# A change to a kernel

A Trainium2 kernel in Tile. Each change is traced through the code before it is run; then its result is given, and at the end why.

## The inputs

From the reference program:

~~~python
D_MODEL = 1024
BATCH = 1
SEQ = 512
DEPTH = 1
D_HEAD = 64
NSA_HEADS = 8
NSA_KV_HEADS = 2
NSA_GROUP = NSA_HEADS // NSA_KV_HEADS
D_NSA = NSA_HEADS * D_HEAD
D_KV = NSA_KV_HEADS * D_HEAD
N_BRANCH = 3
N_GATES = NSA_HEADS * N_BRANCH
CMP_BLOCK = 32
CMP_STRIDE = 16
CMP_HIDDEN = 256
SEL_BLOCK = 64
SEL_TOPK = 16
WINDOW = 512
Q_BLOCK = 64
GMLP_GROUPS = 8
GMLP_GROUP_DIM = 64
D_GMLP = GMLP_GROUPS * GMLP_GROUP_DIM
CHUNK = 128
D_MIX = D_NSA + D_GMLP
D_PROJ = D_NSA + 6 * D_KV + N_GATES + 2 * D_GMLP
SPLITS = (D_NSA, D_NSA + D_KV, D_NSA + 2 * D_KV, D_NSA + 3 * D_KV, D_NSA + 4 * D_KV, D_NSA + 5 * D_KV, D_NSA + 6 * D_KV, D_NSA + 6 * D_KV + N_GATES)
REL_BUCKETS = 32
REL_MAX_DIST = 128
D_FF = 2816
CONV_WIDTH = 3
EPS = 1e-6
NEG_INF = -1e30
FORCED_SCORE = 1e4
_first_inputs = first_inputs
_narrow_inputs = first_inputs
DEPTH_2 = 2
CHUNK_2 = 64
Q_BLOCK_2 = 128
ROPE_THETA = 10000.0
RMS_EPS = 1e-6
A_HEADS = D_MODEL // 128
A_HEAD_DIM = 64
IDX_HEADS = 8
def setup_inputs(seed=0):
    out = dict(first_inputs(seed))
    for name, value in second_inputs(seed + 1).items():
        if name != "x":
            out[name + "_2"] = value
    for name, value in third_inputs(seed + 2).items():
        if name != "x":
            out[name + "_3"] = value
    return out
def setup_inputs(seed=0):
    import zlib
    import numpy as np
    out = dict(_drawn_inputs(seed))
    spreads = {}
    factors = {'cmp_b1_k': 3.767, 'k_norm_cmp': 2.838}
    for name, (base, spread) in spreads.items():
        noise = np.random.default_rng([zlib.crc32(name.encode()), seed]).standard_normal(out[name].shape)
        drawn = base * np.exp(spread * noise) if base else spread * noise
        out[name] = jnp.asarray(drawn.astype(out[name].dtype))
    for name, factor in factors.items():
        out[name] = (out[name] * factor).astype(out[name].dtype)
    return out
~~~

## The kernel

This version passes the check below. Parts that the changes do not touch are left out, as marked.

~~~python
import math
from collections import deque
from contextlib import ExitStack
from functools import partial
import numpy as np
import concourse.bacc as bacc
import concourse.bass as bass
import concourse.tile as tile
from concourse import mybir
from concourse.bass_utils import run_bass_kernel_spmd
F32 = mybir.dt.float32
F32R = mybir.dt.float32r
# ... lines 13 to 17 left out
P = 128
T = 512
KT = 8
NT = 4
EPS = 1e-6
BIG = 1e30
FF = 22
# ... lines 25 to 32 left out
def colvec(v):
    return np.ascontiguousarray(np.asarray(v).reshape(-1, P).T)
class Pack:
    def __init__(self):
        self.parts, self.off, self.n = [], {}, 0
    def add(self, name, a):
        a = np.asarray(a, np.float32)
        self.off[name] = (self.n, a.shape[1])
        self.parts.append(a)
        self.n += a.shape[1]
    def array(self):
        return np.ascontiguousarray(np.concatenate(self.parts, axis=1))
def rel_buckets(dist):
    d = np.maximum(dist, 1).astype(np.float32)
    lb = 16 + (np.log(d / np.float32(16)) / np.float32(math.log(8.0)) * np.float32(16)).astype(np.int32)
    lb = np.clip(lb, 16, 31)
    return np.where(dist < 16, np.maximum(dist, 0), lb)
def prep(i):
    a = {}
    i = {k: np.asarray(v) for k, v in i.items()}
# ... lines 53 to 59 stand in the diff
    cst.add("blk2", blk2)
    cst.add("triu", np.triu(np.ones((P, P))))
    cst.add("tneg", np.where(np.triu(np.ones((P, P))) > 0, 0.0, -BIG))
    cst.add("ge31", (np.arange(P) >= 31).astype(np.float32)[:, None])
    dist = 511 - np.arange(640)
# ... lines 65 to 67 left out
    a["cst"] = cst.array()
# ... lines 69 to 72 left out
    kc, vc, ks, vs, kw, vw = (w[:, 512 + 128 * j : 640 + 128 * j] for j in range(6))
    gates = w[:, 1280:1304]
    u, v = w[:, 1304:1816], w[:, 1816:2328]
    a["b1_win"] = kpieces(np.concatenate([kc, vc, q, ks, kw, u], 1))
# ... lines 77 to 83 left out
    up = kpieces(wu).reshape(2, FF, P, 1024).transpose(1, 0, 2, 3)
# ... lines 85 to 93 left out
    for nm, src in (("gq", "q_norm"), ("gks", "k_norm_slc"), ("gkw", "k_norm_win"), ("gkc", "k_norm_cmp")):
        c.add(nm, np.tile(i[src][0], 2)[:, None])
    cw = i["conv_w"][0].reshape(3, 2, FF, P).transpose(3, 2, 1, 0).reshape(P, FF * 6)
# ... lines 97 to 109 left out
    sb = np.repeat(i["sgu_b"][0].reshape(4, 2, 1, P), 64, axis=2).transpose(1, 2, 0, 3).reshape(P, 512)
    a["b1_sgub"] = np.ascontiguousarray(sb)
    a["b1_c"], a["b1_d"], a["b1_e"] = c.array(), d.array(), e.array()
    for l in range(2):
        w = i["w_in_2"][l]
        qa, ka, va, iq, ik, iw, qb, kb, vb = np.split(w, np.cumsum([512, 512, 512, 256, 32, 8, 512, 512])[:8], axis=1)
        n = f"b2{l}_"
        a[n + "win"] = kpieces(np.concatenate([iq, ik, ik, ik, ik, qa, ka, qb, kb], 1))
# ... lines 118 to 121 left out
        up = np.stack([kpieces(i["w_gate_2"][l]), kpieces(i["w_up_2"][l])], 1)
        a[n + "wup"] = np.ascontiguousarray(up).reshape(2 * FF, P, 1024)
        a[n + "wdn"] = kpieces(i["w_down_2"][l])
    c2 = Pack()
    for l in range(2):
        c2.add(f"g_mix{l}", colvec(i["g_mix_2"][l]))
        c2.add(f"g_ffn{l}", colvec(i["g_ffn_2"][l]))
        c2.add(f"g_sub{l}", colvec(i["g_subln_2"][l]))
        lam = np.concatenate([i[f"lam_{s}_2"][l] for s in ("q1", "q2", "k1", "k2")])
        a[f"b2{l}_lam"] = np.ascontiguousarray(np.broadcast_to(lam, (P, 256)))
# ... lines 132 to 141 stand in the diff
        half = np.where(sw % dim < dim // 2, -1.0, 1.0).astype(np.float32)[:, None]
        a[f"b2_cos{dim}"] = np.ascontiguousarray(np.cos(ang)[sw % (dim // 2)])
        a[f"b2_sin{dim}"] = np.ascontiguousarray(np.sin(ang)[sw % (dim // 2)] * half)
    cm = np.zeros((P, T), np.float32)
    cm[:64, 448:] = BIG
    a["b2_cmask"] = cm
    w = i["w_in_3"][0]
    z, xbc, dt, qkv, gz, ga, gb, gs, gg = np.split(
# ... lines 150 to 155 left out
    up = kpieces(i["w_ffn_in_3"][0]).reshape(2, FF, P, 1024).transpose(1, 0, 2, 3)
    a["b3_wup"] = np.ascontiguousarray(up).reshape(2 * FF, P, 1024)
    a["b3_wdn"] = kpieces(i["w_ffn_down_3"][0])
    c3 = Pack()
    c3.add("g_mix", colvec(i["norm_mix_w_3"][0]))
    c3.add("g_ffn", colvec(i["norm_ffn_w_3"][0]))
    c3.add("g_out", colvec(i["final_norm_w_3"]))
    c3.add("cw", np.concatenate([i["gdn_conv_w_3"][0], i["ssm_conv_w_3"][0]], 1).reshape(4, 36, P).transpose(2, 1, 0).reshape(P, 144))
    c3.add("cb", colvec(i["ssm_conv_b_3"][0]))
    c3.add("d", colvec(np.repeat(i["ssm_d_3"][0], 64)))
    c3.add("nw_ssm", colvec(i["ssm_norm_w_3"][0]))
    c3.add("nw_gdn", colvec(i["gdn_norm_w_3"][0]))
# ... lines 168 to 174 stand in the diff
        self.tc, self.nc, self.aps, self.offs = tc, tc.nc, aps, offs
        self.ctx = ctx
        self.uid = 0
        self.sb = ctx.enter_context(tc.tile_pool(name="sb", bufs=1))
        self.ps = ctx.enter_context(tc.tile_pool(name="ps", bufs=1, space=PSUM))
        self.nsplit = 0
    def n(self, s):
        self.uid += 1
        return f"{s}_{self.uid}"
    def t(self, shape, tag=None, bufs=None, dt=F32, name="t"):
        nm = self.n(name)
        return self.sb.tile(shape, dt, name=nm, tag=tag or nm, bufs=bufs or 1)
    def make_slots(self, n):
        self.slots = deque(range(n))
        self.rings = {}
        self.owned = {}
    def t512(self, dt=F32, name="t"):
        k = self.slots.popleft()
        v = self.t([P, T], tag=f"slot{k}", dt=dt, name=name)
        self.owned[id(v)] = (v, k)
        return v
    def free(self, *items):
        for it in items:
            if isinstance(it, (list, tuple)):
                self.free(*it)
            elif it is not None:
# ... lines 201 to 209 stand in the diff
            if n:
                self.rings[kind] = deque(self.slots.popleft() for _ in range(n))
    def r512(self, kind, dt=F32):
        ring = self.rings[kind]
        ring.rotate(-1)
        return self.t([P, T], tag=f"slot{ring[-1]}", dt=dt, name=kind)
    def small(self, n, dt=F32, name="sm"):
        return self.t([P, n], tag=f"small{n}", bufs=8 if n <= 8 else 2, dt=dt, name=name)
    def banks(self, **kinds):
        self.bank = {k: deque(v) for k, v in kinds.items()}
    def pst(self, kind="mm", name="p"):
        ring = self.bank[kind]
        ring.rotate(-1)
        return self.ps.tile([P, T], F32, name=self.n(name), tag=f"bank{ring[-1]}", bufs=1)
    def load_t512(self, name):
        tl = self.t512(name=name)
        self.nc.sync.dma_start(tl, self.aps[name])
        return tl
    def load_pack(self, name, shared=None):
        ap = self.aps[name]
        if shared is not None:
            shared.append(self.t512(name="pack"))
            tl = shared[-1][:, : ap.shape[1]]
        else:
            tl = self.t([P, ap.shape[1]], tag="pack_" + name, name="pack")
        self.nc.sync.dma_start(tl, ap)
        return {k: tl[:, o : o + n] for k, (o, n) in self.offs[name].items()}
    def load_piece(self, ap):
        nc = self.nc
# ... lines 239 to 246 stand in the diff
    def split(self, src, name="s", tiles=None):
        hi = self.t512(F32R, name + "h") if tiles is None else tiles[0]
        lo = self.t512(F32R, name + "l") if tiles is None else tiles[1]
        self.nc.scalar.copy(hi, src)
        self.nc.vector.tensor_tensor(lo, src, hi.bitcast(F32), op=ALU.subtract)
        return hi, lo
    def lin_T(self, ap, xs, tag="mm", piece=None):
        nk = len(xs)
        out = self.pst(tag)
        k = 0
        while k < nk:
            c = min(8, nk - k)
            wh, wl = piece or self.load_piece(ap[:, k * P : (k + c) * P])
            for j in range(c):
                s = slice(j * P, (j + 1) * P)
                self.mm3(out, (wh[:, s], wl[:, s]), xs[k + j], k + j == 0, k + j == nk - 1)
            k += c
        return out
    def lin_tok(self, ap, n, xs, done):
        c = 1024 // n
        pieces = [self.load_piece(ap[:, k * n : min(k + c, KT) * n]) for k in range(0, KT, c)]
        mm = self.nc.tensor.matmul
        for tt in range(NT):
            ps = self.pst("mm")[:, :n]
            ts = slice(tt * P, (tt + 1) * P)
# ... lines 272 to 278 left out
    def scaled(self, o, scale, name):
        t = self.t512(F32R, name + "h"), self.t512(F32R, name + "l")
        self.norm_in(o, scale, *t)
        return t
    def mm3(self, out, w, x, start=True, stop=True):
        mm = self.nc.tensor.matmul
        mm(out, w[0], x[0], start=start, stop=False)
        mm(out, w[0], x[1], start=False, stop=False)
        mm(out, w[1], x[0], start=False, stop=stop)
    def scores(self, q, k, qt, masks, mx, sm):
# ... lines 289 to 295 left out
        tb = []
# ... lines 297 to 306 left out
    def turned(self, t, qt):
        nc = self.nc
        n = P * (qt + 1)
        pt = self.pst("tr", "tr")
        for kt in range(qt + 1):
            ks = slice(kt * P, (kt + 1) * P)
            nc.tensor.transpose(pt[:, ks], t[:, ks], self.C["ident"])
# ... lines 314 to 323 left out
        for _ in range(3):
# ... lines 325 to 327 left out
    def bcast_cols(self, col_of_tt, tag="at"):
        ps = self.pst(tag, "bc")
        for tt in range(NT):
            self.nc.tensor.matmul(ps[:, tt * P : (tt + 1) * P], col_of_tt(tt), self.C["ident"], start=True, stop=True)
        return ps
    def bcast_pairs(self, cols, tag="at"):
        e = self.tmp(name="bexp").rearrange("p (t h d) -> p t h d", t=NT, h=2)
        self.nc.vector.tensor_copy(e, cols.unsqueeze(3).to_broadcast([P, NT, 2, 64]))
        return self.bcast_cols(lambda tt: e[:, tt].rearrange("p h d -> p (h d)"), tag)
    def stat(self, scale=None, ways=1):
        return {"acc": [], "n": 0, "scale": scale, "ways": ways}
    def stat_add(self, st, k, src):
        nc = self.nc
        scale = 1.0 if st["scale"] is None else st["scale"][:, k : k + 1]
        accs, i = st["acc"], st["n"] % st["ways"]
        if len(accs) <= i:
            accs.append(self.t512(name="sqacc"))
            nc.scalar.activation(accs[i], src, AF.Square, scale=scale)
        else:
            sq = self.tmp(name="sq")
            nc.scalar.activation(sq, src, AF.Square, scale=scale)
            eng = nc.vector if i else nc.gpsimd
            eng.tensor_tensor(accs[i], accs[i], sq, op=ALU.add)
        st["n"] += 1
    def col_sums(self, *accs):
        ps = self.pst("at", "ss")
# ... lines 354 to 360 stand in the diff
    def stat_end(self, st):
        v = self.small(4)
        self.nc.vector.tensor_scalar(v, self.col_sums(*st["acc"]), 1.0 / 1024, EPS, op0=ALU.mult, op1=ALU.add)
        self.free(st["acc"])
        r = self.t([P, NT], tag="rcol", bufs=4, name="rcol")
        self.rsqrt(r, v)
        return r
    def bcast_row(self, r):
        pb = self.bcast_cols(lambda tt: r[:, tt : tt + 1].to_broadcast([P, P]))
        rbc = self.t512(name="rbc")
        self.nc.scalar.copy(rbc, pb)
        return rbc
    def norm_in(self, x, g, hi, lo):
        self.nc.scalar.activation(hi, x, AF.Copy, scale=g)
# ... lines 375 to 390 stand in the diff
        D = self.load_pack("b1_d", b1_late)
        D.update(self.load_pack("b1_e", b1_late))
        rcol = self.stat_end(st)
        rbc = self.bcast_row(rcol)
        def proj(m, piece=None):
            ps = self.lin_T(win[m], xg, piece=piece)
            o = self.t512(name=f"pr{m}")
            nc.vector.tensor_tensor(o, ps, rbc, op=ALU.mult)
            return o
        qk, pss = [], self.pst("qss", "qss")
        def proj_qk(m):
            qk.append(proj(2 + m))
            sq = self.tmp(name="qsq")
            nc.scalar.activation(sq, qk[m], AF.Square)
            for tt in range(NT):
                nc.tensor.matmul(
                    pss[:, tt * 12 + 2 * m : tt * 12 + 2 * m + 2], sq[:, tt * P : (tt + 1) * P], C["blk2"],
                    start=True, stop=True,
                )
        def windows(src, s):
# ... lines 411 to 422 left out
            return [self.split(b.rearrange("p j n -> p (j n)"), "blk") for b in blk]
        hts = []
        def hidden(blk, s):
            ps = self.pst("hd", "hid")
            w1 = self.aps["b1_cw1" + s]
            for c in range(4):
                w = self.load_piece(w1[:, c * 1024 : (c + 1) * 1024])
# ... lines 430 to 434 left out
            h = self.r512("cmp")[:64, :256]
            nc.vector.tensor_tensor(h, ps[:64, :256], D["b1" + s][:64], op=ALU.add)
            h2 = self.gelu2(h, self.r512("cmp")[:64, :256])
            pt = self.pst("hd", "hT")
            for j in range(2):
                nc.tensor.transpose(pt[:, j * 64 : (j + 1) * 64], h2[:, j * P : (j + 1) * P], C["ident"][:64, :64])
            hT = self.t512(name="hT")
            hts.append(hT)
# ... lines 443 to 449 stand in the diff
            proj_qk(m)
        hT = hidden(kblk, "k")
        w2 = D["w2k"].rearrange("p (j m) -> p j m", j=2)
        ps = self.pst("hd", "kcmp")
        for j in range(2):
            nc.tensor.matmul(ps[:, :64], w2[:, j], hT[:, j], start=j == 0, stop=j == 1)
        kcr = self.r512("cmp")[:, :64]
        nc.vector.tensor_copy(kcr, ps[:, :64])
# ... lines 458 to 464 stand in the diff
        rk = self.small(1)
        self.rsqrt(rk, vk)
        ps = self.pst("hd", "kcb")
        nc.tensor.matmul(ps[:, :64], rk[:64].to_broadcast([64, P]), C["ident"][:64, :64], start=True, stop=True)
        kcn = self.r512("cmp")[:, :64]
        nc.vector.scalar_tensor_tensor(kcn, kcr, B["gkc"], ps[:, :64], op0=ALU.mult, op1=ALU.mult)
        kc2 = self.split(kcn, tiles=[self.t([P, 64], dt=F32R, name="kcp") for _ in range(2)])
# ... lines 472 to 478 left out
        for g in range(2):
            hrep = self.r512("cmp")[:, :256].rearrange("p (j r n) -> p j r n", j=2, r=4)
            nc.vector.tensor_copy(hrep, hT[:, :, 32 * g : 32 * g + 32].unsqueeze(2).to_broadcast([P, 2, 4, 32]))
# ... lines 482 to 515 left out
        for h in range(8):
            rh = rd[h : h + 1, :]
            for j, (c0, n) in enumerate(((0, 512), (512, 128))):
# ... lines 519 to 522 left out
                row = self.r512("cmp")[:, :n]
# ... lines 524 to 536 left out
        for m in range(6):
            pb = self.bcast_pairs(r48.rearrange("p (t c) -> p t c", t=NT)[:, :, 2 * m : 2 * m + 2])
# ... lines 539 to 543 left out
        self.banks(mm=(0, 1, 2), at=(3, 4), hd=(5,), rel=(6, 7))
        for qt in range(NT):
            nv = 8 * qt + 7
            for g in range(2):
                ps = self.pst("rel", "sc")
                hs, ts, ns = slice(64 * g, 64 * g + 64), slice(qt * P, (qt + 1) * P), slice(32 * g, 32 * g + nv + 1)
# ... lines 550 to 555 left out
                mx = self.small(4)
# ... lines 557 to 562 left out
                sm = self.small(4)
                for r in range(4):
                    nc.scalar.activation(
                        pc[:, r, :nv], pc[:, r, :nv], AF.Exp, bias=mx[:, r : r + 1], scale=-1.0,
                        accum_out=sm[:, r : r + 1],
# ... lines 568 to 576 left out
                pt = self.pst("hd", "pcT")
                nc.tensor.transpose(pt[:, :P], pc.rearrange("p r n -> p (r n)"), C["ident"])
# ... lines 579 to 581 left out
        ss, g2 = self.small(4), []
# ... lines 583 to 595 left out
        for tt in range(NT):
# ... lines 597 to 631 left out
        mix = [None] * KT
        self.banks(mm=(0, 1), s=(2, 3, 4), tr=(5, 6), o=(7,), at=(2, 3, 4))
        self.set_ring(cmp=0, stile=6, pts=6)
        for r in range(4):
            O = self.pst("o", "O")
            for g in range(2):
                nc.tensor.matmul(O[64 * g : 64 * g + 64], vpad[:, g, r], pcT[g], start=True, stop=False)
            for br in range(2):
                for qt in range(NT):
                    N = P * (qt + 1)
                    mx, sm, f = self.small(2), self.small(2), self.small(2)
                    tb = self.scores(
# ... lines 644 to 648 left out
                    pts = []
# ... lines 650 to 652 left out
                    for kt in range(qt + 1):
                        for g in range(2):
                            nc.tensor.matmul(
                                O[64 * g : 64 * g + 64, qt * P : N],
                                vtok[kt][:, br * P + 64 * g : br * P + 64 * g + 64], pts[g][:, kt * P : (kt + 1) * P],
                                start=False, stop=br == 1 and qt == 3 and kt == 3,
                            )
            self.free(qs[r], strip[r], strip[4 + r])
            mix[r] = self.split(O, "o")
# ... lines 662 to 665 left out
            else:
                ms = ((0, 1, 2), (3, 4, 5), (6, 7))[r - 1]
                self.out_proj(x, self.aps["b1_wout"][:, :, 512:], mix[4:], None, [], ms)
        self.free(ks, pcT, vtk, vps, mix[4:])
        self.set_ring(stile=0, pts=0)
        mix = mix[:4]
        st = self.stat()
        hg = self.out_proj(x, self.aps["b1_wout"][:, :, :512], mix, B["g_ffn"], [st])
# ... lines 674 to 714 stand in the diff
        rbc = self.bcast_row(rcol)
        def table(name):
            t = self.t512(name="tab")
            nc.sync.dma_start(t, self.aps[name])
            nc.vector.tensor_tensor(t, t, rbc, op=ALU.mult)
# ... lines 720 to 727 stand in the diff
        def doneA(tt, ps):
            nc.vector.tensor_scalar(
                iw[:, tt], ps[:, :8], rcol[:, tt : tt + 1], 1.0 / 16, op0=ALU.mult, op1=ALU.mult
# ... lines 731 to 737 stand in the diff
            nc.vector.match_replace(sc, m8, sc, -3e38)
        for qt in range(1, NT):
            N = P * (qt + 1)
            sc = self.t512(name="isc")
            msl.append(sc)
            for h in range(8):
                hs = slice(32 * (h % 4), 32 * (h % 4) + 32)
                ps = self.pst("s", "is")
                self.mm3(ps[:, :N], [p[hs, qt * P : N] for p in idx[h // 4]], [p[hs, :N] for p in idx[2]])
                w = iw[:, qt, h : h + 1]
                if h == 0:
                    nc.vector.tensor_scalar(sc[:, :N], ps[:, :N], 0.0, w, op0=ALU.max, op1=ALU.mult)
                else:
                    r = self.tmp(name="relu")
                    nc.scalar.activation(r[:, :N], ps[:, :N], AF.Relu)
                    nc.vector.scalar_tensor_tensor(sc[:, :N], r[:, :N], w, sc[:, :N], op0=ALU.mult, op1=ALU.add)
            nc.gpsimd.memset(sc[:64, N - 64 : N], -BIG)
            masks.append(sc[:, :N])
            top += [partial(top8, sc[:, :N]) for _ in range(16)]
            top.append(
                partial(nc.vector.tensor_scalar, sc[:, :N], sc[:, :N], -2e38, BIG, op0=ALU.is_gt, op1=ALU.mult)
# ... lines 759 to 765 stand in the diff
        vB = [self.t512(name="vB") for _ in range(NT)]
        for c in range(2):
            self.lin_tok(
                A["wtC"][:, c * 2048 : (c + 1) * 2048], 256, xg,
                lambda tt, ps: nc.scalar.activation(
                    vB[tt][:, c * 256 : (c + 1) * 256], ps, AF.Copy, scale=rcol[:, tt : tt + 1]
# ... lines 772 to 774 left out
        lp = self.tmp(name="lam")
        nc.sync.dma_start(lp[:, :256], self.aps[f"b2{l}_lam"])
        nc.vector.tensor_tensor(lp[:, :128], lp[:, :128], lp[:, 128:256], op=ALU.mult)
        ls, nlam = self.small(2), self.t([P, 1], tag="nlam", bufs=2, name="nlam")
        nc.vector.tensor_reduce(ls, lp[:, :128].rearrange("p (a d) -> p a d", a=2), axis=AX.X, op=ALU.add)
        le = self.small(2)
        nc.scalar.activation(le, ls, AF.Exp)
        nc.vector.scalar_tensor_tensor(nlam, le[:, 1:2], -lam_init, le[:, :1], op0=ALU.add, op1=ALU.subtract)
        gsub = self.t([P, 1], tag="gsub", bufs=2, name="gsub")
# ... lines 784 to 818 stand in the diff
                nc.vector.reciprocal(f, sm)
                pts = []
                for g in range(2):
                    nc.vector.tensor_scalar(tb[g][:, :N], tb[g][:, :N], f[:, g : g + 1], None, op0=ALU.mult)
                    pts.append(self.turned(tb[g], qt))
                for kt in range(qt + 1):
                    for g in range(2):
                        nc.tensor.matmul(
# ... lines 827 to 834 stand in the diff
            if u < 7:
                qk.append(heads(*order[u + 1]))
            if u == 6:
# ... lines 838 to 855 stand in the diff
        st2 = self.stat()
        hg = self.out_proj(x, A["wout"][:, :, :512], mix, G[f"g_ffn{l}"], [st2])
        self.free(mix)
        rbc2 = self.bcast_row(self.stat_end(st2))
# ... lines 860 to 871 stand in the diff
            nc.scalar.activation(out, out, AF.Silu)
        return out
    def block3(self, x, xg, rcol, Q, g_next, stats):
        nc, C = self.nc, self.C
        mm = nc.tensor.matmul
        win = self.aps["b3_win"]
        c4 = lambda ap: ap.rearrange("p (c i) -> p c i", c=NT)
# ... lines 879 to 885 stand in the diff
            t = self.r512("row")
            full = rows[:, :]
            nc.sync.dma_start(t[:, c0:], bass.AP(full.tensor, full.offset + r * T + c0, [[0, P], [1, T - c0]]))
            return t
        def to_rows(cols, n, r0):
            ps = self.pst("at", "rows")
            for tt in range(NT):
                nc.tensor.transpose(ps[:n, ts(tt)], cols[:, tt], C["ident"])
            t = self.tmp(name="rowt")[:n]
            nc.scalar.copy(t, ps[:n])
            nc.sync.dma_start(rows[r0 : r0 + n, :], t)
        ps = self.pst("at")
        wh, wl = self.load_piece(self.aps["b3_wsm"])
        for k in range(KT):
            s = slice(k * 32, (k + 1) * 32)
            self.mm3(ps[:32], (wh[:, s], wl[:, s]), xg[k], k == 0, k == KT - 1)
        raw = self.tmp(name="sv")[:32]
        nc.scalar.copy(raw, ps[:32])
        ps = self.pst("at", "svT")
        for tt in range(NT):
            nc.tensor.transpose(ps[:, tt * 32 : tt * 32 + 32], raw[:, ts(tt)], C["ident"][:32, :32])
# ... lines 907 to 923 left out
        nc.scalar.activation(y, y, AF.Exp, scale=-1.0)
# ... lines 925 to 938 left out
        ps = self.pst("at", "cum")
# ... lines 940 to 946 left out
        ps = self.pst("at", "last")
        mm(cols(ps), C["ident"][:, 127:128].to_broadcast([P, P]), cum2, start=True, stop=True)
        nc.vector.tensor_tensor(eend, cols(ps), cumc, op=ALU.subtract)
        nc.scalar.activation(eend, eend, AF.Exp)
        nc.scalar.activation(elast, cols(ps), AF.Exp)
        def decay(h, out):
            row = spread(h)
            for tt in range(NT):
                nc.vector.scalar_tensor_tensor(
                    out[:, ts(tt)], row[:, ts(tt)], cumc[:, tt, h : h + 1], C["tneg"], op0=ALU.subtract, op1=ALU.min
# ... lines 957 to 962 left out
        dA, dE = (self.tc.dram_tile([8, P, T], F32, name=n) for n in ("dA", "dE"))
        dK = self.tc.dram_tile([8, P, T], F32, name="dK")
# ... lines 965 to 967 left out
        AT, pss = {}, self.pst("ss", "kss")
        for h in range(8):
            k = self.conv4(8 + h, self.lin_T(win[8 + h], xg), rbc, Q, self.t512(name="k"))
            nc.sync.dma_start(dK[h], k)
            sq = self.tmp(name="ksq")
# ... lines 973 to 979 stand in the diff
            nc.sync.dma_start(dE[h], e)
            AT[h] = self.t512(name="AT")
            nc.vector.tensor_tensor(AT[h], kk, e, op=ALU.mult)
        nc.vector.tensor_scalar(k32, pss[:, :32], EPS, None, op0=ALU.add)
        nc.vector.reciprocal(rr, k32)
# ... lines 985 to 990 left out
        for h in range(8):
            nc.vector.tensor_tensor(AT[h], AT[h], spread(48 + h), op=ALU.mult)
            for b in range(4):
                nc.sync.dma_start(sysap(dAT, h, b), c4(AT[h])[32 * b : 32 * b + 32, :, 32 * b : 32 * b + 32])
            nc.sync.dma_start(dA[h], AT[h])
            self.free(AT[h])
        self.set_ring(subst=2)
        sa, sT = ([self.t512(name="sys") for _ in range(2)] for _ in range(2))
        r16 = lambda ap: ap.rearrange("p (j i) -> p j i", j=16)
        half = lambda d, c: r16(d[:, c * T : (c + 1) * T])
# ... lines 1001 to 1004 left out
        for k in range(31):
            src = r16(sT[k // 16])[:, k % 16, : k + 1]
            for c in range(2):
# ... lines 1008 to 1011 left out
                pr = self.r512("subst")[:, : n * (k + 1)].rearrange("p (i j) -> p i j", i=n)
# ... lines 1013 to 1088 left out
        self.set_ring(row=5, e=4)
        self.banks(mm=(0, 1), at=(2,), tr=(3,), o=(4, 6), yo=(5, 7))
# ... lines 1091 to 1107 left out
        for g in range(2):
            Bg, Cg = BC[g], BC[2 + g]
            xs = xsg[4 * g : 4 * g + 4]
            pt = self.pst("tr", "Bt")
            for tt in range(NT):
                nc.tensor.transpose(pt[:, ts(tt)], Bg[:, ts(tt)], C["ident"])
# ... lines 1114 to 1122 left out
            for tt in range(NT):
                pt = self.pst("tr", "xt")
                for m in range(4):
                    nc.tensor.transpose(pt[:, m * P : (m + 1) * P], xs[m][:, ts(tt)], C["ident"])
# ... lines 1127 to 1184 left out
        self.set_ring(row=2, e=0)
        self.banks(mm=(0, 1), at=(4,), tr=(2, 3), pv=(5, 6), lv=(5, 6), o=(7,))
# ... lines 1187 to 1195 left out
        def delta(h, q, vt, zt):
# ... lines 1197 to 1200 left out
            pt = self.pst("tr", "vt")
            for tt in range(NT):
                nc.tensor.transpose(pt[:, ts(tt)], vt[:, ts(tt)], C["ident"])
            vb, kbe, kd = vt, self.t512(name="kbe"), self.t512(name="kd")
            nc.vector.tensor_tensor(c4(vb), c4(pt), per_head(vbs, h), op=ALU.mult)
            pt = self.pst("tr", "kt")
            for tt in range(NT):
                nc.tensor.transpose(pt[:, ts(tt)], kn[:, ts(tt)], C["ident"])
# ... lines 1209 to 1213 left out
            qk = em
            nc.vector.tensor_tensor(qk, ps, em, op=ALU.mult)
            sq = self.tmp(name="qsq")
# ... lines 1217 to 1225 left out
            O = self.pst("o", "O")
            S, ss = None, self.small(4)
            for tt in range(NT):
# ... lines 1229 to 1236 left out
                if tt < 3:
# ... lines 1238 to 1246 left out
                    S = S2
# ... lines 1248 to 1252 left out
            oT = self.tmp(name="oT")
            nc.vector.tensor_tensor(c4(oT), c4(O), r.unsqueeze(2).to_broadcast([P, NT, P]), op=ALU.mult)
            pt = self.pst("tr", "oT")
            for tt in range(NT):
                nc.tensor.transpose(pt[:, ts(tt)], oT[:, ts(tt)], C["ident"])
# ... lines 1258 to 1267 left out
        for m in range(KT):
            if m in (0, 4):
                join_T(2 + m // 4)
            py = self.lin_T(self.aps["b3_wps"][m], ys)
# ... lines 1272 to 1275 left out
        for h in range(8):
            delta(h, *unit)
            if h < 7:
                unit = qvz(h + 1)
            if h >= 3:
# ... lines 1281 to 1287 stand in the diff
            py = self.lin_T(self.aps["b3_wpg"][m], yg)
            nc.vector.scalar_tensor_tensor(t, t, 1.0, py, op0=ALU.add, op1=ALU.mult)
            pt = self.tmp(name="part")
            nc.sync.dma_start(pt, dP[m])
            nc.gpsimd.tensor_tensor(t, t, pt, op=ALU.add)
            mg.append(self.scaled(t, 0.5, "mg"))
        self.free(yg, xg, rbc, gates, csl)
        st2 = self.stat()
        hg = self.out_proj(x, self.aps["b3_wout"], mg, Q["g_ffn"], [st2])
        self.free(mg)
        rbc2 = self.bcast_row(self.stat_end(st2))
        return self.ffn(
            x, lambda f: self.swiglu(self.aps["b3_wup"], f, hg, rbc2), self.aps["b3_wdn"], hg, rbc2, g_next, stats
        )
    def swiglu(self, w, f, hg, rbc):
        nc = self.nc
        pg = self.lin_T(w[2 * f], hg)
        g = self.tmp(name="g")
        nc.vector.tensor_tensor(g, pg, rbc, op=ALU.mult)
        nc.scalar.activation(g, g, AF.Silu)
        nc.gpsimd.tensor_tensor(g, g, rbc, op=ALU.mult)
# ... lines 1309 to 1311 left out
    def ffn(self, x, ff, wdn, hg, rbc, g_next, stats):
        h = FF // 2
        act = [ff(f) for f in range(h)]
        self.out_proj(x, wdn[:, :, : h * P], act, None, [])
        self.free(act)
        act = [ff(f) for f in range(h, FF)]
        self.free(hg, rbc)
        r = self.out_proj(x, wdn[:, :, h * P :], act, g_next, stats)
        self.free(act)
        return r
    def out_proj(self, x, w, xs, g, stats, ms=range(KT)):
        nc = self.nc
        hg = []
        for m in ms:
            ps = self.lin_T(w[m], xs)
            nc.vector.tensor_tensor(x[m], x[m], ps, op=ALU.add)
            if g is not None:
                t = (self.t512(F32R, "xh"), self.t512(F32R, "xl"))
                self.norm_in(x[m], g[:, m : m + 1], *t)
                hg.append(t)
            for st in stats:
                self.stat_add(st, m, x[m])
        return hg
    def gelu2(self, x, out):
        nc = self.nc
        nc.scalar.activation(out, x, AF.Square)
        nc.vector.scalar_tensor_tensor(out, out, 1.0 / 0.044715, x, op0=ALU.add, op1=ALU.mult)
        nc.scalar.activation(out, out, AF.Tanh, scale=0.044715 * GELU_C)
        nc.vector.scalar_tensor_tensor(out, out, 1.0, x, op0=ALU.add, op1=ALU.mult)
# ... lines 1341 to 1365 stand in the diff
                nc.sync.dma_start(x[k], aps["xT"][:, k])
        if stage == 2:
            st = b.stat()
            xg = b.xg_tiles()
            for k in range(KT):
                b.norm_in(x[k], G["g_mix0"][:, k : k + 1], *xg[k])
                b.stat_add(st, k, x[k])
        if stage in (2, 3):
            st1 = b.stat()
            xg = b.block2(0, x, xg, st, G, G["g_mix1"], [st1])
            st2 = b.stat()
            gfm = b.t([P, KT], name="gfm")
            nc.vector.tensor_tensor(gfm, G["g_final"], Q["g_mix"], op=ALU.mult)
            st3 = b.stat(G["g_final"])
            xg = b.block2(1, x, xg, st1, G, gfm, [st2, st3])
            r1 = b.stat_end(st2)
            v, r2 = b.small(4), b.small(4)
            nc.vector.tensor_tensor(v, r1, r1, op=ALU.mult)
            nc.vector.scalar_tensor_tensor(v, b.col_sums(*st3["acc"]), 1.0 / 1024, v, op0=ALU.mult, op1=ALU.mult)
            nc.vector.tensor_scalar(v, v, EPS, None, op0=ALU.add)
# ... lines 1386 to 1388 left out
            rbc = b.bcast_row(r1)
# ... lines 1390 to 1392 left out
        if stage in (3, 4):
            if stage == 4:
                st = b.stat()
                xg = b.xg_tiles()
# ... lines 1397 to 1400 left out
            st = b.stat()
            b.block3(x, xg, r2, Q, None, [st])
            rbc = b.bcast_row(b.stat_end(st))
# ... lines 1404 to 1407 left out
def kernel(**inputs):
    arrays, offs = prep(inputs)
    nc = bacc.Bacc("TRN2", target_bir_lowering=False, num_devices=1)
    aps, feed = {}, {}
    for name, a in arrays.items():
        feed["in_" + name] = a
        aps[name] = nc.dram_tensor("in_" + name, a.shape, mybir.dt.from_np(a.dtype), kind="ExternalInput").ap()
# ... lines 1415 to 1420 left out
~~~

## The check

Each version is built for the chip and then run in the instruction-level simulator with its race detector on. The run must end, and the outputs must be finite and agree with the reference within bounds. A version can fail by a data race, a semaphore race, a deadlock, NaN or inf, wrong values, a read of memory that it has not written, or a refusal by the build. The simulator fills memory that was never written with NaN and refuses most reads of bytes that still belong to an earlier tile. Tile gives a tile its slot at its first write; tiles of one tag take their slots in the order in which the code first writes them, while other ready work may be reordered; a deadlock over slots is found when the kernel is built. The race detector takes semaphore waits and drains, with what follows from them, as order. Queue order serves between TensorE's matmuls and transposes, except in the row-tile case below; on another engine it does not order a compute instruction's write after an earlier compute instruction's read, whatever the distance. It also counts as data races, when nothing orders them, two engines on one PSUM bank and 32-partition quadrant, reads included; two matmuls from different row tiles of one tiling mode into one bank and quadrant; and two Pool instructions in which different Q7 cores both read or both write the same 16 partitions, the cores being counted from each operand's start partition. A wait on an engine's compute instruction covers its earlier compute instructions. Most reads of SBUF or PSUM bytes last written under another tensor's name are refused, padding included.

## Change 1, to the kernel above

~~~diff
--- before.py
+++ after.py
@@ -53,7 +53,7 @@
     a["xT"] = np.ascontiguousarray(i["x"][0].T.reshape(KT, P, T).transpose(1, 0, 2))
     cst = Pack()
     cst.add("ident", np.eye(P))
-    cst.add("ones", np.ones((P, P)))
+    cst.add("ones", np.ones((P, 1)))
     blk2 = np.zeros((P, 2))
     blk2[:64, 0] = 1
     blk2[64:, 1] = 1
@@ -132,10 +132,6 @@
     c2.add("g_final", colvec(i["g_final_2"]))
     a["b2_c"] = c2.array()
     sw = np.arange(P)
-    rc = Pack()
-    for dim in (64, 32):
-        rc.add(f"rot{dim}", np.eye(P)[(sw // dim) * dim + (sw + dim // 2) % dim])
-    a["b2_rot"] = rc.array()
     for dim in (64, 32):
         inv = np.float32(10000.0) ** (-np.arange(0, dim, 2, dtype=np.float32) / np.float32(dim))
         ang = (np.arange(T, dtype=np.float32)[:, None] * inv[None, :]).T
@@ -168,7 +164,7 @@
     c3.add("dtb", np.broadcast_to(np.concatenate([i["ssm_dt_bias_3"][0], i["gdn_dt_bias_3"][0]]), (P, 24)))
     c3.add("alog", np.broadcast_to(np.concatenate([i["ssm_a_log_3"][0], i["gdn_a_log_3"][0]]), (P, 24)))
     a["b3_c"] = c3.array()
-    offs = {"b3_c": c3.off, "b2_c": c2.off, "b2_rot": rc.off, "cst": cst.off, "b1_c": c.off, "b1_d": d.off, "b1_e": e.off}
+    offs = {"b3_c": c3.off, "b2_c": c2.off, "cst": cst.off, "b1_c": c.off, "b1_d": d.off, "b1_e": e.off}
     return a, offs
 class Build:
     def __init__(self, tc, aps, offs, ctx):
@@ -201,9 +197,6 @@
                 self.slots.append(self.owned.pop(id(it))[1])
     def tmp(self, dt=F32, name="tmp"):
         return self.t([P, T], tag="tmp", bufs=self.TMP, dt=dt, name=name)
-    def pad(self):
-        self.pads.rotate(-1)
-        return self.pads[-1]
     def set_ring(self, **kinds):
         for kind, n in kinds.items():
             self.slots.extend(self.rings.pop(kind, ()))
@@ -239,8 +232,7 @@
         n = ap.shape[1]
         raw = self.t([P, 1024], tag="wraw", bufs=self.WR, name="wraw")[:, :n]
         nc.sync.dma_start(raw, ap)
-        hi = self.t([P, 1024], tag="whi", bufs=self.WS, dt=F32R, name="whi")[:, :n]
-        lo = self.t([P, 1024], tag="wlo", bufs=self.WS, dt=F32R, name="wlo")[:, :n]
+        hi, lo = (self.t([P, 1024], tag=tg, bufs=self.WS, dt=F32R, name=tg)[:, :n] for tg in ("whi", "wlo"))
         nc.scalar.copy(hi, raw)
         nc.vector.tensor_tensor(lo, raw, hi.bitcast(F32), op=ALU.subtract)
         return hi, lo
@@ -354,7 +346,7 @@
         for tt in range(NT):
             for i, a in enumerate(accs):
                 self.nc.tensor.matmul(
-                    ps[:, tt : tt + 1], a[:, tt * P : (tt + 1) * P], self.C["ones"][:, :1],
+                    ps[:, tt : tt + 1], a[:, tt * P : (tt + 1) * P], self.C["ones"],
                     start=i == 0, stop=i == len(accs) - 1,
                 )
         return ps[:, :NT]
@@ -375,16 +367,16 @@
         self.nc.vector.scalar_tensor_tensor(lo, x, g, hi.bitcast(F32), op0=ALU.mult, op1=ALU.subtract)
     def xg_tiles(self):
         return [(self.t512(F32R, "xh"), self.t512(F32R, "xl")) for _ in range(KT)]
-    def block1(self, x, B, g_next, stats):
+    def block1(self, x, B, first, g_next, stats):
         nc, C = self.nc, self.C
         self.banks(mm=(0, 1, 2), at=(3, 4), hd=(5,), rel=(6,), qss=(7,))
         self.set_ring(cmp=4)
         win, wtok, wv = self.aps["b1_win"], self.aps["b1_wtok"], self.aps["b1_wv"]
-        first = self.load_piece(win[0])
         st = self.stat(ways=2)
         xg = self.xg_tiles()
         for k in range(KT):
             self.norm_in(x[k], B["g_attn"][:, k : k + 1], *xg[k])
+        second = self.load_piece(win[1])
         for k in range(KT):
             self.stat_add(st, k, x[k])
         b1_late = []
@@ -443,7 +435,7 @@
             hT = hT[:, :128].rearrange("p (j n) -> p j n", j=2)
             nc.vector.tensor_scalar(hT, pt[:, :128].rearrange("p (j n) -> p j n", j=2), 0.5, None, op0=ALU.mult)
             return hT
-        kc, vc = proj(0, first), proj(1)
+        kc, vc = proj(0, first), proj(1, second)
         kblk, vblk = windows(kc, "k"), windows(vc, "v")
         self.free(kc, vc)
         for m in range(2):
@@ -458,7 +450,7 @@
         ksq = self.r512("cmp")[:, :64]
         nc.scalar.activation(ksq, kcr, AF.Square)
         ps = self.pst("hd", "kcss")
-        nc.tensor.matmul(ps[:64, :1], ksq[:64], C["ones"][:64, :1], start=True, stop=True)
+        nc.tensor.matmul(ps[:64, :1], ksq[:64], C["ones"][:64], start=True, stop=True)
         vk = self.small(1)
         nc.gpsimd.memset(vk, 1.0)
         nc.vector.tensor_scalar(vk[:64], ps[:64, :1], 1.0 / 64, EPS, op0=ALU.mult, op1=ALU.add)
@@ -674,41 +666,43 @@
         self.free(mix)
         rbc = self.bcast_row(self.stat_end(st))
         wup = self.aps["b1_wup"]
+        self.set_ring(cv=3)
         def ff(f):
             cv = []
             for h in range(2):
                 ps = self.lin_T(wup[2 * f + h], hg)
-                up = self.pad()[:, 1:]
-                nc.vector.tensor_tensor(up[:, 2:], ps, rbc, op=ALU.mult)
+                up = self.r512("cv")
+                nc.vector.tensor_tensor(up, ps, rbc, op=ALU.mult)
                 cw = lambda j: B["conv_w"][:, f * 6 + h * 3 + j : f * 6 + h * 3 + j + 1]
                 o = self.tmp(name="cv")
                 nc.scalar.activation(
-                    o, up[:, 2:], AF.Identity, scale=cw(2), bias=B["conv_b"][:, 2 * f + h : 2 * f + h + 1]
+                    o, up, AF.Identity, scale=cw(2), bias=B["conv_b"][:, 2 * f + h : 2 * f + h + 1]
                 )
-                nc.vector.scalar_tensor_tensor(o, up[:, 1 : T + 1], cw(1), o, op0=ALU.mult, op1=ALU.add)
-                nc.vector.scalar_tensor_tensor(o, up[:, :T], cw(0), o, op0=ALU.mult, op1=ALU.add)
+                for j in (1, 2):
+                    late = o[:, j:]
+                    nc.vector.scalar_tensor_tensor(late, up[:, : T - j], cw(2 - j), late, op0=ALU.mult, op1=ALU.add)
                 cv.append(o)
             nc.scalar.activation(cv[1], cv[1], AF.Silu)
             nc.vector.tensor_tensor(cv[0], cv[0], cv[1], op=ALU.mult)
             return self.split(cv[0], "act")
-        return self.ffn(x, ff, self.aps["b1_wdn"], hg, rbc, g_next, stats)
-    def rope(self, ps, rot, cs, sn):
+        r = self.ffn(x, ff, self.aps["b1_wdn"], hg, rbc, g_next, stats)
+        self.set_ring(cv=0)
+        return r
+    def rope(self, ps, dim, cs, sn):
         nc = self.nc
-        raw = self.r512("rope")
-        nc.scalar.copy(raw, ps)
-        pr = self.pst("rt", "rot")
-        nc.tensor.matmul(pr, rot, raw, start=True, stop=True)
-        o = self.r512("rope")
-        t = self.r512("rope")
-        nc.gpsimd.tensor_tensor(o, raw, cs, op=ALU.mult)
-        nc.vector.tensor_tensor(t, pr, sn, op=ALU.mult)
+        o, t = (self.r512("rope") for _ in range(2))
+        nc.scalar.copy(o, ps)
+        for p in range(0, P, dim):
+            for a, b in ((p, p + dim // 2), (p + dim // 2, p)):
+                nc.scalar.dma_start(t[a : a + dim // 2], o[b : b + dim // 2])
+        nc.gpsimd.tensor_tensor(o, o, cs, op=ALU.mult)
+        nc.vector.tensor_tensor(t, t, sn, op=ALU.mult)
         nc.gpsimd.tensor_tensor(o, o, t, op=ALU.add)
         return o
     def block2(self, l, x, xg, st, G, g_next, stats):
         nc, C = self.nc, self.C
         A = {k: self.aps[f"b2{l}_{k}"] for k in ("win", "wtA", "wtB", "wtC", "wout", "wup", "wdn")}
-        R = self.load_pack("b2_rot")
-        self.banks(mm=(0, 1), rt=(2,), s=(3, 4), tr=(5,), o=(6,), at=(7,))
+        self.banks(mm=(0, 1), s=(2, 3, 4), tr=(5,), o=(6, 7), at=(7,))
         self.set_ring(stile=6, pts=4, rope=4)
         cmask = self.load_t512("b2_cmask")
         rcol = self.stat_end(st)
@@ -720,8 +714,8 @@
             return t
         ci, si, cs, sn = (table(n) for n in ("b2_cos32", "b2_sin32", "b2_cos64", "b2_sin64"))
         self.free(rbc)
-        rotated = lambda m, rot, c, s: self.rope(self.lin_T(A["win"][m], xg), R[rot], c, s)
-        idx = [self.split(rotated(m, "rot32", ci, si), "idx") for m in range(3)]
+        rotated = lambda m, dim, c, s: self.rope(self.lin_T(A["win"][m], xg), dim, c, s)
+        idx = [self.split(rotated(m, 32, ci, si), "idx") for m in range(3)]
         self.free(ci, si)
         vA = [self.t512(name="vA") for _ in range(NT)]
         iw = self.t([P, NT, 8], tag="iw", bufs=2, name="iw")
@@ -731,7 +725,7 @@
             )
             nc.scalar.activation(vA[tt][:, :256], ps[:, 8:264], AF.Copy, scale=rcol[:, tt : tt + 1])
         self.lin_tok(A["wtA"], 264, xg, doneA)
-        masks, msl, top = [cmask[:, 384:]], [], []
+        masks, msl, top, last = [cmask[:, 384:]], [], [], [None]
         def top8(sc):
             m8 = self.t([P, 8], tag="m8", bufs=4, name="m8")
             nc.vector.max(m8, sc)
@@ -759,7 +753,7 @@
             )
         self.free(idx)
         heads = lambda q, k: (
-            self.scaled(rotated(q, "rot64", cs, sn), -0.125, "q"), self.split(rotated(k, "rot64", cs, sn), "k")
+            self.scaled(rotated(q, 64, cs, sn), -0.125, "q"), self.split(rotated(k, 64, cs, sn), "k")
         )
         mix = [None] * KT
         qk = [heads(11, 15)]
@@ -784,35 +778,39 @@
         nc.vector.tensor_scalar(gsub, G[f"g_sub{l}"], 1.0 - lam_init, None, op0=ALU.mult)
         def attend_diff(h, q, k):
             O = self.pst("o", "O")
+            s0, ss = self.small(4), self.small(4)
+            sq = self.tmp(name="osq")
             for qt in range(NT):
-                N = P * (qt + 1)
-                mx, sm, f = self.small(2), self.small(2), self.small(2)
+                N, ts = P * (qt + 1), slice(qt * P, (qt + 1) * P)
+                mx, sm, f = self.small(2), self.small(2), self.small(1)
                 tb = self.scores(q, k, qt, [cmask[:, T - N :]] * 2, mx, sm)
-                nc.vector.reciprocal(f, sm)
-                nc.vector.tensor_tensor(f[:, 1:2], f[:, 1:2], nlam, op=ALU.mult)
-                nc.vector.tensor_scalar(tb[0][:, :N], tb[0][:, :N], f[:, :1], None, op0=ALU.mult)
-                nc.vector.scalar_tensor_tensor(
-                    tb[0][:, :N], tb[1][:, :N], f[:, 1:2], tb[0][:, :N], op0=ALU.mult, op1=ALU.add
+                nc.vector.reciprocal(f, sm[:, 1:2])
+                nc.vector.scalar_tensor_tensor(f, f, nlam, sm[:, :1], op0=ALU.mult, op1=ALU.mult)
+                last[0] = nc.vector.scalar_tensor_tensor(
+                    tb[0][:, :N], tb[1][:, :N], f, tb[0][:, :N], op0=ALU.mult, op1=ALU.add
                 )
+                nc.gpsimd.tensor_copy(s0[:, qt : qt + 1], sm[:, :1])
                 pts = self.turned(tb[0], qt)
                 for kt in range(qt + 1):
                     nc.tensor.matmul(
-                        O[:, qt * P : N], vB[kt][:, h * P : (h + 1) * P], pts[:, kt * P : (kt + 1) * P],
-                        start=kt == 0, stop=kt == qt,
+                        O[:, ts], pts[:, kt * P : (kt + 1) * P], vB[kt][:, h * P : (h + 1) * P], start=kt == 0, stop=kt == qt
                     )
+                nc.scalar.activation(sq[:, ts], O[:, ts], AF.Square, accum_out=ss[:, qt : qt + 1])
             self.free(q, k)
-            ob, sq = self.tmp(name="ob"), self.tmp(name="osq")
-            nc.scalar.copy(ob, O)
-            nc.scalar.activation(sq, ob, AF.Square)
             v, r = self.small(4), self.small(4)
-            nc.vector.tensor_scalar(v, self.col_sums(sq), 1.0 / 128, EPS, op0=ALU.mult, op1=ALU.add)
+            nc.vector.scalar_tensor_tensor(v, s0, EPS, s0, op0=ALU.mult, op1=ALU.mult)
+            nc.vector.scalar_tensor_tensor(v, ss, 1.0 / 128, v, op0=ALU.mult, op1=ALU.add)
             self.rsqrt(r, v)
-            pb = self.bcast_cols(lambda tt: r[:, tt : tt + 1].to_broadcast([P, P]))
-            nc.vector.scalar_tensor_tensor(ob, ob, gsub, pb, op0=ALU.mult, op1=ALU.mult)
-            mix[4 + h] = self.split(ob, "o")
-        def attend_sparse(m, q, k):
-            O = self.pst("o", "O")
+            c4 = lambda ap: ap.rearrange("p (c i) -> p c i", c=NT)
+            ob = self.tmp(name="ob")
+            nc.vector.tensor_tensor(c4(ob), c4(O), r.unsqueeze(2).to_broadcast([P, NT, P]), op=ALU.mult)
+            pt = self.pst("tr", "oT")
             for qt in range(NT):
+                ts = slice(qt * P, (qt + 1) * P)
+                nc.tensor.transpose(pt[:, ts], ob[:, ts], C["ident"])
+            mix[4 + h] = self.scaled(pt, gsub, "o")
+        def attend_sparse(m, q, k, O, qts):
+            for qt in qts:
                 N = P * (qt + 1)
                 mx, sm, f = self.small(2), self.small(2), self.small(2)
                 tb = self.scores(q, k, qt, [masks[qt]] * 2, mx, sm)
@@ -827,8 +825,9 @@
                             O[64 * g : 64 * g + 64, qt * P : N], vA[kt][:, (2 * m + g) * 64 : (2 * m + g + 1) * 64],
                             pts[g][:, kt * P : (kt + 1) * P], start=kt == 0, stop=kt == qt,
                         )
-            self.free(q, k)
-            mix[m] = self.split(O, "o")
+            if qt == 3:
+                self.free(q, k)
+                mix[m] = self.split(O, "o")
         order = [(11, 15), (12, 16), (13, 17), (14, 18), (3, 7), (4, 8), (5, 9), (6, 10)]
         out_a = lambda ms: self.out_proj(x, A["wout"][:, :, 512:], mix[4:], None, [], ms)
         for u in range(8):
@@ -838,18 +837,28 @@
                 self.free(xg, cs, sn)
             if u < 4:
                 attend_diff(u, *qk[u])
-                for f in top[u * len(top) // 4 : (u + 1) * len(top) // 4]:
-                    f()
-            else:
-                attend_sparse(u - 4, *qk[u])
+                if u == 0:
+                    for f in top[:34]:
+                        f()
+                elif u == 3:
+                    with self.tc.issue_after(last[0].ins):
+                        for f in top[34:]:
+                            f()
+            elif u == 5:
+                Os = [self.pst("o", "O") for _ in range(2)]
+                for qts in (range(3), [3]):
+                    for m in range(2):
+                        attend_sparse(m, *qk[4 + m], Os[m], qts)
+            elif u > 5:
+                attend_sparse(u - 4, *qk[u], self.pst("o", "O"), range(NT))
             if u == 3:
                 self.free(vB)
                 self.lin_tok(
                     A["wtB"], 256, xg,
                     lambda tt, ps: nc.scalar.activation(vA[tt][:, 256:], ps, AF.Copy, scale=rcol[:, tt : tt + 1]),
                 )
-            if u >= 4:
-                out_a(range(2 * u - 8, 2 * u - 6))
+            if u >= 5:
+                out_a(((), (0, 1, 2), (3, 4, 5), (6, 7))[u - 4])
         self.free(vA, msl, cmask, mix[4:])
         self.set_ring(stile=0, pts=0, rope=0)
         mix = mix[:4]
@@ -860,12 +869,13 @@
         return self.ffn(x, lambda f: self.swiglu(A["wup"], f, hg, rbc2), A["wdn"], hg, rbc2, g_next, stats)
     def conv4(self, m, ps, rbc, Q, out):
         nc = self.nc
-        up = self.pad()
-        nc.vector.tensor_tensor(up[:, 3:], ps, rbc, op=ALU.mult)
+        up = self.r512("cv")
+        nc.vector.tensor_tensor(up, ps, rbc, op=ALU.mult)
         cw = lambda j: Q["cw"][:, 4 * m + j : 4 * m + j + 1]
-        nc.scalar.activation(out, up[:, 3:], AF.Copy, scale=cw(3))
-        for j in (2, 1, 0):
-            nc.vector.scalar_tensor_tensor(out, up[:, j : j + T], cw(j), out, op0=ALU.mult, op1=ALU.add)
+        nc.scalar.activation(out, up, AF.Copy, scale=cw(3))
+        for j in (1, 2, 3):
+            late = out[:, j:]
+            nc.vector.scalar_tensor_tensor(late, up[:, : T - j], cw(3 - j), late, op0=ALU.mult, op1=ALU.add)
         if m >= 24:
             nc.scalar.activation(out, out, AF.Silu, bias=Q["cb"][:, m - 24 : m - 23])
         else:
@@ -879,7 +889,7 @@
         ts = lambda tt: slice(tt * P, (tt + 1) * P)
         per_head = lambda ap, h: ap[:, :, h].unsqueeze(2).to_broadcast([P, NT, P])
         self.banks(mm=(0, 1), at=(2, 3), kk=(4, 5), ss=(6,), lv=(7,))
-        self.set_ring(row=3)
+        self.set_ring(row=3, cv=3)
         rows = self.tc.dram_tile([56, T], F32, name="rows")
         rbc = self.bcast_row(rcol)
         def spread(r, c0=0):
@@ -973,7 +983,7 @@
             nc.scalar.activation(sq, k, AF.Square)
             kk = self.pst("kk", "kk")
             for tt in range(NT):
-                mm(pss[:, tt * 8 + h : tt * 8 + h + 1], sq[:, ts(tt)], C["ones"][:, :1], start=True, stop=True)
+                mm(pss[:, tt * 8 + h : tt * 8 + h + 1], sq[:, ts(tt)], C["ones"], start=True, stop=True)
                 mm(kk[:, ts(tt)], k[:, ts(tt)], k[:, ts(tt)], start=True, stop=True)
             self.free(k)
             e = decay(16 + h, self.tmp(name="em"))
@@ -1281,7 +1291,7 @@
                 gates.append(gate(60 + len(gates)))
         while len(gates) < 8:
             gates.append(gate(60 + len(gates)))
-        self.set_ring(row=0)
+        self.set_ring(row=0, cv=0)
         mg = []
         for m in range(KT):
             t = gates[m]
@@ -1341,25 +1351,23 @@
         return out
 def bass_strided(ap, dims):
     return bass.AP(ap.tensor, ap.offset, [list(ap.ap[0])] + [list(d) for d in dims])
-NS = 61
+NS = 66
 def build(tc, aps, offs, out, stage=3, x0=None):
     with ExitStack() as ctx:
         b = Build(tc, aps, offs, ctx)
-        b.TMP, b.WR, b.WS = 7, 3, 3
+        b.TMP, b.WR, b.WS = 4, 4, 3
         b.banks(mm=(0, 1), at=(2, 3, 4), s=(2, 3, 4), tr=(5, 6), o=(7,))
         nc = tc.nc
         b.make_slots(NS)
-        b.pads = deque(b.t([P, T + 3], name="pad") for _ in range(3))
-        for p in b.pads:
-            nc.gpsimd.memset(p[:, :3], 0.0)
         x = [b.t([P, T], name=f"x{k}") for k in range(KT)]
         if stage in (1, 3):
             B = b.load_pack("b1_c")
+            first = b.load_piece(aps["b1_win"][0])
             for k in range(KT):
                 nc.sync.dma_start(x[k], aps["xT"][:, k])
             b.C, G, Q = (b.load_pack(n) for n in ("cst", "b2_c", "b3_c"))
             st = b.stat()
-            xg = b.block1(x, B, G["g_mix0"], [st])
+            xg = b.block1(x, B, first, G["g_mix0"], [st])
         else:
             b.C, G, Q = (b.load_pack(n) for n in ("cst", "b2_c", "b3_c"))
             for k in range(KT):
~~~

### Trace

1. The hunks, in order.
   - `cst` "ones" shrinks from [P,P] to [P,1]. Its visible readers (`col_sums`, the `kcss` matmul, `kss`) drop their `[:, :1]`.
   - `b2_rot` and its offsets go.
   - `pad()` goes, with the three [P,515] pads and their memsets.
   - `load_piece` builds `whi`/`wlo` in a generator.
   - `block1` receives `first` from `build` and loads `second` after the `norm_in` loop.
   - `ff` and `conv4` use `r512("cv")`, a ring of 3 slots, with shifted outputs.
   - `rope` swaps halves by DMA on the scalar queue instead of a matmul. Bank kind `rt` goes.
   - `block2` banks become s=(2,3,4), o=(6,7), at=(7,).
   - `attend_diff` is transposed and normalised late. `attend_sparse` takes `O` and `qts`. The unit loop is reordered, with `issue_after`.
   - NS goes 61→66, TMP 7→4, WR 3→4.

2. Ones. `ps[:, tt:tt+1]` takes lhsT `a` [128,128] and rhs [128,1], which is legal. `C["ones"][:64]` gives [64,1] against `ksq[:64]` [64,64], output [64,1]. Uses of "ones" in left-out lines cannot be judged.

3. `first` and `second`. `first` is written in `build` once `B` is loaded; `load_piece` needs neither `b.C` nor `x`. Could the tags lock? WS is 3: `first` holds one whi/wlo pair and `second` another. No printed load between them and `proj(0, first)`, `proj(1, second)` asks for more than the third. `win[1]` is the piece `proj(1)` used to load. Closed.

4. Block 1 convolution. Before, `up[:, 2:]` held x[t], `up[:, 1:T+1]` held x[t-1] with cw(1), and `up[:, :T]` held x[t-2] with cw(0). Now j=1 adds `up[:, :511]` times cw(1) into `o[:, 1:]`, and j=2 adds `up[:, :510]` times cw(0) into `o[:, 2:]`. These are the same taps, and the absent zeros are simply not added. `o` is fully written by the Identity activation first. All of `up` is written by the tensor_tensor, so no padding is read.
   `conv4`: j=1,2,3 use cw(2),cw(1),cw(0) with delays 1,2,3. The old loop read `up[:, j:j+T]`, a delay of 3-j, with cw(j). These are equal. The input and output `late` are one access pattern, not partly overlapping ones.

5. Slots for `cv`. In `set_ring`, n=0 returns a ring's slots and `if n:` skips taking new ones. Block 3 takes 3 at the start and gives them back with `row=0, cv=0`, after the `delta`/`qvz` loop. A former need of at most 61 plus 3 is at most 64, below 66. In block 1's ffn: hg 16, act 22, rbc 1, cv 3 = 42.

6. Rope. dim=64 gives p=0,64 and DMAs t[0:32]←o[32:64], t[32:64]←o[0:32], then the same at 64: four, covering all 128 partitions. dim=32 gives eight DMAs of 16 partitions, the last t[112:128]←o[96:112]. The old matrix was a permutation that is its own inverse, so the matmul gave this same swap.
   Could `nc.gpsimd.tensor_tensor(o, o, cs)` overwrite `o` while a DMA still reads it? The DMAs are traced earlier as readers of `o`, and Tile adds the write-after-read wait. The Vector multiply of `t` likewise waits for all the DMAs that write `t`; the Trainium skill's DMA page counts data as landed only at the full completion increment. These are plain fp32 copies, legal from the scalar queue. Ring of 4, two tiles per call: `split` or `scaled` reads `o` before the ring returns two calls later.

7. `attend_diff` arithmetic. The old weight was t0/s0 + nlam·t1/s1. Now f = (1/s1)·nlam·s0 and t0 + f·t1 is s0 times the old. O is then s0 times the old output. v = EPS·s0² + ss/128, so r = rsqrt(v) and O·r equals the old normalised value. The scale `1/128` matches the 128 columns summed by `accum_out` per query row. The body of `rsqrt` is partly left out; its input is positive and finite, since s0 is at most 512 after the maximum is removed.

8. Orientation. lhsT is now `pts` [key, query] and rhs `vB` [key, 128], giving O[query, dv] at `ts`. For qt=0 one matmul; for qt=3 four, start at kt=0, stop at kt=3. Does start at qt=1 damage columns of qt=0? The Trainium skill's PSUM page says first_mm clears bits, not data, and the qt=0 group is complete. `c4(O)` times `r.unsqueeze(2)` pairs chunk qt with r[:, qt]. Four transposes into `pt` restore [dv, token], and `scaled(pt, gsub)` applies gsub per dv partition. The Vector op there has one PSUM input.

9. Bank sharing. ScalarE reads `O[:, ts]` between matmul groups in the same bank; Tile serialises two engines on one bank of a tensor, so there is no collision. Kind `o` yields 6,7,6,7 for u=0..3, then 6,7 for the two `Os`, 6 at u=6 and 7 at u=7. Does `at` on bank 7 interleave? Its visible uses are before the loop (`stat_end`, `bcast_row`) and after it; `col_sums` and `bcast_cols` have left `attend_diff`. `Os[0]` is first written before `Os[1]`. Closed.

10. Small tiles and `sq`. `small4` has 8 buffers; each unit takes s0, ss, v, r, so reuse comes two units later. `s0` is filled one column per qt by GpSimd and `ss` one column per qt by ScalarE, all four of each before `v` reads them. `sm` is SBUF, so GpSimd may read it. `sq` holds one tmp buffer during a unit and `ob` follows it: two of 4. Whether `scores` or the block 3 code in left-out lines needs more than 4 live tmps cannot be judged. The visible case in `ff` needs two.

11. Masks. `top` has 3·(16+1) = 51 entries. `top[:34]` finishes qt=1 and 2 at u=0; `top[34:]` finishes qt=3 at u=3. The first reader, u=5, takes qts 0,1,2 for both m, then 3. `issue_after(last[0].ins)` adds edges only from later Vector instructions to an earlier one.

12. Unit loop. At u=4 nothing is attended. At u=5 qk[4] and qk[5] are used; `if qt == 3` is false after range(3) (qt=2) and true after [3], so each pair is freed once. `out_a` covers (0,1,2),(3,4,5),(6,7), each of 8 once, after mix[4:7] and mix[7] exist.
    Slots at u=5: xg 16, cmask 1, rings 14, cs/sn 2, vA 4, msl 3, mix 8, qk 12 = 60. At u=6 before freeing xg: 40 + mix 12 + qk 8 = 60. At u=3: 44 + mix 6 + qk 8 = 58. All are below 66.

13. Space change per partition in bytes: slots +10240, WR +4096, TMP -6144, pads about -6180, rot pack -1024, ones -508. The net is roughly +480. The total rests on left-out packs, so the margin cannot be formed; the growth is small.

14. Weighing. No printed line fails. The riskiest new access is the in-place GpSimd write of `o` in `rope` after the DMA reads, closed by Tile's tracked wait. What remains open is TMP=4 against unseen tmp users, and the few hundred bytes of space. The forecast is that the version passes.

Verdict before the run: it passes the check (chance of passing: 77 in 100).

### Result

The version passed the check.

## Why change 1 passed

A near version deadlocked:

~~~text
DeadlockException: Deadlock detected!
Tile wlo_11_72 (needed by I-76, InstTensorTensor from kernel.py::240) is waiting for a slot of tag 'wlo0' of pool 'sb' (bufs=1); all of that tag's slots are held by wraw_10_71.
Tile wlo_33_124 (needed by I-128, InstTensorTensor from kernel.py::240) is waiting for a slot of tag 'wlo1' of pool 'sb' (bufs=1); all of that tag's slots are held by wraw_32_123.
Tile wlo_71_284 (needed by I-288, InstTensorTensor from kernel.py::240) is waiting for a slot of tag 'wlo2' of pool 'sb' (bufs=1); all of that tag's slots are held by wraw_70_283.
[cut]
~~~

From that version to this one:

~~~diff
--- before.py
+++ after.py
@@ -231,10 +231,7 @@
         nc = self.nc
         n = ap.shape[1]
-        self.wr.rotate(-1)
-        raw, lo = (
-            self.t([P, 1024], tag=f"wlo{self.wr[-1]}", dt=dt, name=nm)[:, :n] for dt, nm in ((F32, "wraw"), (F32R, "wlo"))
-        )
+        raw = self.t([P, 1024], tag="wraw", bufs=self.WR, name="wraw")[:, :n]
         nc.sync.dma_start(raw, ap)
-        hi = self.t([P, 1024], tag="whi", bufs=self.WS, dt=F32R, name="whi")[:, :n]
+        hi, lo = (self.t([P, 1024], tag=tg, bufs=self.WS, dt=F32R, name=tg)[:, :n] for tg in ("whi", "wlo"))
         nc.scalar.copy(hi, raw)
         nc.vector.tensor_tensor(lo, raw, hi.bitcast(F32), op=ALU.subtract)
@@ -1355,9 +1352,9 @@
 def bass_strided(ap, dims):
     return bass.AP(ap.tensor, ap.offset, [list(ap.ap[0])] + [list(d) for d in dims])
-NS = 68
+NS = 66
 def build(tc, aps, offs, out, stage=3, x0=None):
     with ExitStack() as ctx:
         b = Build(tc, aps, offs, ctx)
-        b.TMP, b.WS, b.wr = 5, 3, deque(range(5))
+        b.TMP, b.WR, b.WS = 4, 4, 3
         b.banks(mm=(0, 1), at=(2, 3, 4), s=(2, 3, 4), tr=(5, 6), o=(7,))
         nc = tc.nc
~~~

The near version most plainly breaks in `load_piece`. There `raw` and `lo` are both created with `tag=f"wlo{self.wr[-1]}"`, and the default is one buffer per tag. `raw` takes that slot at its first write, the DMA. `lo` first needs a slot at `tensor_tensor(lo, raw, hi.bitcast(F32), op=ALU.subtract)`, the same instruction that reads `raw`. The slot cannot be released before that read, and the read cannot run before the slot is free.

The message names this cycle: `wlo_11_72` waits for tag `wlo0`, held by `wraw_10_71`, at an `InstTensorTensor`. The same pairing appears for `wlo1` and `wlo2`.

The passing version gives `raw` the tag `"wraw"` with `bufs=self.WR`, and draws `hi` and `lo` from `"whi"` and `"wlo"` with `bufs=self.WS`. So the subtract's output never needs the slot of its own input. The kernel before the change also had these three tags, and the generator line only rewrites how two are created.

The deciding rule is that a slot is taken at first write and held until the tile's last use, read or write; here that use is the subtract's read of `raw`, and the message shows the slot still held. The near version gives no program, so nothing reaches a chip.

The trace in hindsight. Step 3 came nearest: it asked "Could the tags lock?" but counted only how many `whi`/`wlo` pairs are held, not whether `lo` shares a slot with `raw`. Step 14 placed the main risk in `rope` instead. Recounted and correct: 51 entries in `top`, slot totals 60, 60 and 58 against 66, and a net of 480 bytes.

Steps 2, 7 and 10 rest partly on left-out lines: other uses of "ones", `rsqrt` and `scores`. The reuse distance of `small4` in step 10 assumes `rsqrt` takes none. The pass settles, for the build and simulator, the doubts over TMP=4 and space.

To carry over. When weight-staging tiles are given new pool tags, check that an instruction's output tile does not need the single slot still held by a tile that the same instruction reads.
